# A change to a kernel

A Trainium2 kernel in Tile for eight cores. Each change is traced through the code before it is run; then its result is given, and at the end why.

## The inputs

From the reference program:

~~~python
D_MODEL = 1024
BATCH = 1
SEQ = 256
DEPTH = 1
HEAD_DIM = 64
A_HEADS = D_MODEL // (2 * HEAD_DIM)
A_KV_HEADS = 2
A_GROUP = A_HEADS // A_KV_HEADS
A_WIDTH = A_HEADS * HEAD_DIM
A_KV_WIDTH = A_KV_HEADS * HEAD_DIM
WINDOW = 128
B_HEADS = D_MODEL // (2 * HEAD_DIM)
B_WIDTH = B_HEADS * HEAD_DIM
MOBA_BLOCK = 256
MOBA_TOPK = 3
MOBA_CHUNK = 64
N_BUCKETS = 32
MAX_DISTANCE = 128
DN_ALPHA = (2.0 * DEPTH) ** 0.25
DN_BETA = (8.0 * DEPTH) ** -0.25
LN_EPS = 1e-5
NEG = -1e30
ATTN_SCALE = HEAD_DIM ** -0.5
IN_SIZES = (A_WIDTH, A_KV_WIDTH, A_KV_WIDTH, A_WIDTH,
            B_WIDTH, B_WIDTH, B_WIDTH, B_WIDTH,
            D_MODEL, D_MODEL)
IN_TOTAL = sum(IN_SIZES)
kernel_name = "hybrid_swa_sink_moba_gated_deepnorm"
_drawn_inputs = setup_float32
def setup_float32(seed: int = 0) -> dict:
    key = jax.random.key(0)
    ks = jax.random.split(key, 20)
    x = jax.random.normal(ks[0], (BATCH, SEQ, D_MODEL), jnp.float32)
    col_scale = (1.0, 1.0, DN_BETA, 1.0, 1.0, 1.0, DN_BETA, 1.0, 1.0, 1.0)
    blocks = [jax.random.normal(ks[1 + i], (DEPTH, D_MODEL, n), jnp.float32) * (D_MODEL ** -0.5 * s)
              for i, (n, s) in enumerate(zip(IN_SIZES, col_scale))]
    w_in = jnp.concatenate(blocks, axis=-1)
    b_gate = 0.1 * jax.random.normal(ks[11], (DEPTH, 2 * D_MODEL), jnp.float32)
    sinks = 0.5 * jax.random.normal(ks[12], (DEPTH, A_HEADS), jnp.float32)
    rel_table = 0.5 * jax.random.normal(ks[13], (N_BUCKETS, A_HEADS + B_HEADS), jnp.float32)
    w_out_a = jax.random.normal(ks[14], (DEPTH, A_WIDTH, D_MODEL), jnp.float32) * (A_WIDTH ** -0.5 * DN_BETA)
    w_out_b = jax.random.normal(ks[15], (DEPTH, B_WIDTH, D_MODEL), jnp.float32) * (B_WIDTH ** -0.5 * DN_BETA)
    w_out = jax.random.normal(ks[16], (DEPTH, D_MODEL, D_MODEL), jnp.float32) * (D_MODEL ** -0.5 * DN_BETA)
    ln_gamma = 1.0 + 0.01 * jax.random.normal(ks[17], (DEPTH, D_MODEL), jnp.float32)
    ln_beta = 0.01 * jax.random.normal(ks[18], (DEPTH, D_MODEL), jnp.float32)
    return {"x": x, "w_in": w_in, "b_gate": b_gate, "sinks": sinks, "rel_table": rel_table,
            "w_out_a": w_out_a, "w_out_b": w_out_b, "w_out": w_out,
            "ln_gamma": ln_gamma, "ln_beta": ln_beta}
def setup_float32(seed=0):
    import zlib
    import numpy as np
    out = dict(_drawn_inputs(seed))
    spreads = {}
    factors = {'b_gate': 8.0,
     'sinks': 8.0,
     'rel_table': 8.0,
     'w_out_a': 4.368,
     'w_out_b': 4.12,
     'w_out': 3.023,
     'ln_gamma': 5.739,
     'ln_beta': 5.802}
    for name, (base, spread) in spreads.items():
        noise = np.random.default_rng([zlib.crc32(name.encode()), seed]).standard_normal(out[name].shape)
        drawn = base * np.exp(spread * noise) if base else spread * noise
        out[name] = __import__('jax').numpy.asarray(drawn.astype(out[name].dtype))
    for name, factor in factors.items():
        out[name] = (out[name] * factor).astype(out[name].dtype)
    return out
def setup_inputs():
    return {k: jnp.asarray(v).astype(jnp.bfloat16) for k, v in setup_float32(0).items()}
~~~

## The kernel

This version passes the check below.

~~~python
import math
import numpy as np
import concourse.bass as bass
from concourse import mybir
BF = mybir.dt.bfloat16
F32 = mybir.dt.float32
ACT = mybir.ActivationFunctionType
ALU = mybir.AluOpType
AX = mybir.AxisListType
CORES = ("core_a", "core_b", "hbm")
QUAD = ("core_b", "hbm")
GROUPS = [list(range(8))]
NEG = -1e30
ALPHA = 2.0 ** 0.25
LN_EPS = 1e-5
UW = 385
C_SEL4, C_SELT, C_MEAN, C_HOT = 0, 128, 384, 512
def input_shard_spec():
    return {
        "rel_table": (None, CORES),
        "b_gate": (None, CORES),
        "sinks": (None, QUAD),
        "w_out_a": (None, None, QUAD),
        "w_out_b": (None, None, QUAD),
        "w_out": (None, QUAD, None),
    }
def _bucket(n):
    n = np.maximum(n, 0)
    nf = np.maximum(n, 1).astype(np.float32)
    large = 16 + (np.log(nf / np.float32(16)) / np.float32(math.log(8.0)) * np.float32(16)).astype(np.int32)
    large = np.minimum(large, 31)
    return np.where(n < 16, n, large)
def _constants():
    import ml_dtypes
    bf = np.zeros((128, C_HOT + 2 * UW), np.float32)
    p = np.arange(128)
    for g in range(4):
        bf[g, C_SEL4:C_SEL4 + 128] = p % 4 == g
    for g in range(4):
        for a in range(16):
            bf[p % 16 == a, C_SELT + 128 * (a // 8) + 32 * g + 4 * (a % 8) + g] = 1.0
    bf[:, C_MEAN:C_MEAN + 128] = -1.0 * (p[:, None] % 16 == p[None, :] % 64 // 4)
    dist = 255 - np.arange(UW)
    b = _bucket(dist)
    for s in range(UW - 1):
        for h in range(2):
            if dist[s] >= 0:
                bf[b[s], C_HOT + h * UW + s] = 1.0
            if dist[s] < 0 or (h == 0 and dist[s] >= 128):
                bf[32, C_HOT + h * UW + s] = NEG
    bf[32, C_HOT + 2 * UW - 1] = NEG
    f = ((p[:, None] % 64 // 4) == (p[None, :] % 64 // 4)) / 1024.0
    return bf.astype(ml_dtypes.bfloat16), f.astype(np.float32)
def kernel(tc, ins, outs):
    nc = tc.nc
    x = ins["x"][0]
    w_in = ins["w_in"][0]
    out = outs[0][0]
    cbf_np, cf_np = _constants()
    cbf_d = nc.inline_tensor(cbf_np, name="cbf")
    cf_d = nc.inline_tensor(cf_np, name="cf32")
    with tc.sbuf_pool(name="sb", bufs=1) as sb, tc.psum_pool(name="ps", bufs=1) as psp, tc.manual_schedule():
        def T(shape, dtype, name):
            return sb.tile(shape, dtype, name=name)
        def P(bank, name, shape=(128, 512), dtype=F32):
            return psp.tile(list(shape), dtype, name=name, tag=f"bank{bank}")
        yall = T([128, 8, 256], BF, "yall")
        acc = T([128, 2056], BF, "acc")
        fall = T([128, 8, 256], BF, "fall")
        HALF = [slice(0, 64), slice(64, 128)]
        CS = [slice(0, 512), slice(512, 1024)]
        PIECES = [slice(0, 512), slice(512, 1024), slice(1024, 1540), slice(1540, 1796), slice(1796, 2052)]
        GS = [slice(32 * g, 32 * g + 32) for g in range(4)]
        pid = nc.sync.partition_id()
        tab = T([33, 2], BF, "tab")
        xs = T([128, 2, 1024], BF, "xs")
        cbf = T([128, C_HOT], BF, "cbf_s")
        hot = T([33, 2 * UW], BF, "hot")
        sk = T([2, 1], BF, "sk")
        ident = T([128, 128], BF, "ident")
        anti = T([128, 128], BF, "anti")
        nc.scalar.dma_start(out=xs[:, 0, :], in_=x[0:128, :])
        nc.scalar.dma_start(out=hot[:], in_=cbf_d[0:33, C_HOT:])
        nc.scalar.dma_start(out=xs[:, 1, :], in_=x[128:256, :])
        nc.gpsimd.dma_start(out=tab[0:32, :], in_=ins["rel_table"][:, :])
        nc.gpsimd.dma_start(out=sk[:], in_=ins["sinks"].rearrange("o h -> h o"))
        sel4 = cbf[0:4, C_SEL4:C_SEL4 + 128]
        warm = T([128, 512], BF, "warm")
        onesq = T([128, 128], BF, "onesq")
        nc.gpsimd.memset(onesq[:], 1.0)
        nc.gpsimd.affine_select(ident[:], onesq[:], pattern=[[1, 128]], compare_op=ALU.is_equal, fill=0.0, base=0, channel_multiplier=-1)
        nc.gpsimd.affine_select(anti[:], onesq[:], pattern=[[1, 128]], compare_op=ALU.is_equal, fill=0.0, base=-127, channel_multiplier=1)
        nc.vector.memset(warm[:], 0.0)
        nc.vector.memset(tab[32:33, :], 1.0)
        head = T([2, 2, 128], BF, "head")
        nc.gpsimd.affine_select(head[:], onesq[0:2, 0:128].unsqueeze(1).to_broadcast([2, 2, 128]), pattern=[[1, 2], [0, 128]], compare_op=ALU.is_equal, fill=0.0, base=0, channel_multiplier=-1)
        warm2 = T([128, 1], F32, "warm2")
        nc.scalar.activation(warm2[:], warm[:, 0:1], ACT.Exp)
        wq = T([128, 8, 8, 64], BF, "wq")
        wsrc = w_in.rearrange("(k p) c -> p k c", p=128)
        bgall = T([1, 256], BF, "bgall")
        b2 = pid // 4
        b1 = (pid // 2) % 2
        b21 = (b2 + b1) // 2
        b20 = (b2 + pid % 2) // 2
        QA, QB, KA, KB, ZA, ZB, VA, VB = range(8)
        ALLK = slice(0, 8)
        def load(slot, start, ks=ALLK, n=1):
            nc.sync.dma_start(out=wq[:, ks, slot:slot + n, :].rearrange("p k s c -> p k (s c)"), in_=wsrc[:, ks, bass.ds(start, 64 * n)])
        kcol = 512 + 1280 * b2 + 64 * b1 + 192 * b21 + 128 * b20
        vcol = kcol + 128 + 384 * b2
        qcol = 128 * pid + 768 * b2
        load(QA, qcol, slice(0, 4), 2)
        load(QA, qcol, slice(4, 8), 2)
        load(KA, kcol, slice(0, 5))
        load(KB, kcol + 64 * b2, slice(0, 5))
        load(KA, kcol, slice(5, 8))
        load(KB, kcol + 64 * b2, slice(5, 8))
        w_ps = P(7, "w_ps")
        def keep_warm(n):
            for i in range(n):
                nc.tensor.matmul(w_ps[:], lhsT=warm[:, 0:128], rhs=warm[:], start=True, stop=True)
        pid_pe = nc.tensor.partition_id()
        keep_warm(3)
        xT = T([128, 8, 256], BF, "xT")
        XS = [slice(0, 5), slice(5, 8)]
        xps = [[P(2 * a + b, f"xp{a}{b}", (128, XS[b].stop - XS[b].start, 128), BF) for b in range(2)] for a in range(2)]
        def transposed_x(a, b):
            for kk in range(XS[b].start, XS[b].stop):
                nc.tensor.transpose(xps[a][b][:, kk - XS[b].start, :], xs[:, a, 128 * kk:128 * kk + 128], ident[:])
            ts = slice(128 * a, 128 * a + 128)
            if b == 0:
                nc.vector.tensor_copy(xT[:, XS[b], ts], xps[a][b][:])
            else:
                nc.scalar.copy(xT[:, XS[b], ts], xps[a][b][:])
        transposed_x(0, 0)
        nc.gpsimd.dma_start(out=bgall[:], in_=ins["b_gate"][:, :])
        ub = T([2, UW], BF, "ub")
        hank = T([128, 2, 256], BF, "hank")
        up = P(4, "u_ps")
        nc.tensor.matmul(up[0:2, 0:UW], lhsT=tab[:], rhs=hot[:, bass.ds(pid_pe // 4 * UW, UW)], start=True, stop=True)
        nc.scalar.copy(ub[:], up[0:2, 0:UW])
        transposed_x(0, 1)
        skm = T([2, 1], BF, "skm")
        zcol = 768 + 1536 * b2 + 128 * pid
        for s in range(2):
            src = ub[s:s + 1, :]
            win = bass.AP(tensor=src.tensor, offset=src.offset, ap=[src.ap[0], [1, 128], [1, 256]])
            (nc.gpsimd if s == 0 else nc.sync).dma_start(out=hank[:, s, :], in_=win)
        nc.vector.tensor_tensor(skm[:], ub[:, UW - 1:UW], sk[:], ALU.add)
        load(ZA, zcol, slice(0, 4), 2)
        load(ZA, zcol, slice(4, 8), 2)
        load(VA, vcol)
        load(VB, vcol + 64 * b2)
        wg = T([128, 8, 256], BF, "wg")
        for ks in (slice(0, 4), slice(4, 8)):
            nc.sync.dma_start(out=wg[:, ks, :], in_=wsrc[:, ks, bass.ds(3328 + 256 * pid, 256)])
        wo = T([128, 4, 256], BF, "wo")
        with tc.If(pid < 4) as cmp:
            nc.sync.dma_start(out=wo[:], in_=ins["w_out_a"][0].rearrange("(j p) c -> p j c", p=128))
        with cmp.Else():
            nc.sync.dma_start(out=wo[:], in_=ins["w_out_b"][0].rearrange("(j p) c -> p j c", p=128))
        wout = T([128, 2, 1024], BF, "wout")
        wos = ins["w_out"][0].rearrange("(b p) c -> p b c", p=128)
        nc.sync.dma_start(out=wout[:, :, CS[0]], in_=wos[:, :, CS[0]])
        transposed_x(1, 0)
        transposed_x(1, 1)
        with tc.collective(
            replica_groups=GROUPS,
            shared_outs=[yall[HALF[0]], yall[HALF[1]], *[acc[:, c] for c in PIECES], *[fall[g] for g in GS]],
            sems=10,
        ) as cc:
            def proj(slot, name, bank):
                ps = P(bank, name)
                for k in range(8):
                    nc.tensor.matmul(ps[:, 0:256], lhsT=wq[:, k, slot:slot + 2, :].rearrange("p s c -> p (s c)"), rhs=xT[:, k, :], start=(k == 0), stop=(k == 7))
                return ps
            qT = T([128, 256], BF, "qT")
            kT = T([128, 256], BF, "kT")
            sps = [[P(4, "s_ps0", (128, 257)), P(5, "s_ps1", (128, 257))], [P(2, "r_ps0", (128, 129)), P(3, "r_ps1", (128, 129))]]
            SW = [[257, 257], [129, 129]]
            BN = [256, 128]
            def scores_bias(s, b):
                n = BN[b]
                nc.tensor.matmul(sps[b][s][:, 0:n], lhsT=anti[:], rhs=hank[:, s, 256 - n:256], start=True, stop=False)
            def scores_qk(s, b):
                hs, n = HALF[s], BN[b]
                qs = slice(128, 256) if b == 0 else slice(0, 128)
                nc.tensor.matmul(sps[b][s][:, 0:n], lhsT=qT[hs, qs], rhs=kT[hs, 0:n], start=False, stop=True)
            nm = [T([128, 2], F32, f"nm{s}") for s in range(2)]
            pr = [[T([128, SW[b][s]], BF, f"pr{b}{s}") for s in range(2)] for b in range(2)]
            sm = [T([128, 2], F32, f"sm{s}") for s in range(2)]
            def softmax_max(s, b):
                nc.vector.tensor_reduce(nm[s][:, b:b + 1], sps[b][s][:], axis=AX.X, op=ALU.max, negate=True)
            def softmax_exp(s, b):
                nc.scalar.activation(pr[b][s][:], sps[b][s][:], ACT.Exp, bias=nm[s][:, b:b + 1], scale=1.0, accum_out=sm[s][:, b:b + 1])
            dg = [T([128, 2, 128], BF, f"dg{s}") for s in range(2)]
            ri = [T([128, 2], F32, f"ri{s}") for s in range(2)]
            def softmax_diag(s, b):
                nc.vector.reciprocal(ri[s][:, b:b + 1], sm[s][:, b:b + 1])
                nc.vector.tensor_scalar(dg[s][:, b, :], ident[:], ri[s][:, b:b + 1], 0.5, ALU.mult, ALU.mult)
            q_ps = P(6, "q_ps")
            for t in range(2):
                for k in range(8):
                    nc.tensor.matmul(q_ps[:, 128 * t:128 * t + 128], lhsT=wq[:, k, QA:QB + 1, :].rearrange("p s c -> p (s c)"), rhs=xT[:, k, 128 * t:128 * t + 128], start=(k == 0), stop=(k == 7))
            nc.scalar.mul(qT[:], q_ps[:, 0:256], 0.125)
            for b in range(2):
                for s in range(2):
                    nc.tensor.matmul(sps[b][s][:, BN[b]:BN[b] + 1], lhsT=head[:, s, :], rhs=skm[:], start=True, stop=True)
            hb_ps = P(7, "hb_ps")
            hb = T([128, 2], F32, "hb")
            for j in range(2):
                nc.tensor.matmul(hb_ps[:, j:j + 1], lhsT=bgall[:, 128 * j:128 * j + 128], rhs=onesq[0:1, 0:1], start=True, stop=True)
            nc.scalar.mul(hb[:], hb_ps[:, 0:2], 0.5)
            kps = [P(0, "k_ps0", (128, 128)), P(1, "k_ps1", (128, 128))]
            for k in range(8):
                for t in range(2):
                    nc.tensor.matmul(kps[t][:], lhsT=wq[:, k, KA:KB + 1, :].rearrange("p s c -> p (s c)"), rhs=xT[:, k, 128 * t:128 * t + 128], start=(k == 0), stop=(k == 7))
            nc.vector.tensor_copy(kT[:, 0:128], kps[0][:])
            nc.scalar.copy(kT[:, 128:256], kps[1][:])
            for b in range(2):
                for s in range(2):
                    scores_bias(s, b)
            for b in range(2):
                for s in range(2):
                    scores_qk(s, b)
            for s in range(2):
                for b in range(2):
                    softmax_max(s, b)
                    softmax_exp(s, b)
            z_ps = proj(ZA, "z_ps", 1)
            zt = T([128, 256], F32, "zt")
            tps = [P(2, "t_ps0"), P(3, "t_ps1")]
            vps = [P(6, "v_psa"), P(0, "v_psb")]
            yps = [P(4, "y_ps0"), P(5, "y_ps1")]
            pt = [T([128, 384], BF, f"pt{s}") for s in range(2)]
            V = T([128, 2, 2, 64], BF, "V")
            sz = T([128, 256], BF, "sz")
            yT = T([128, 256], BF, "yT")
            def transposed_p(s):
                nc.tensor.matmul(tps[s][:, 128:256], lhsT=pr[0][s][:, 0:128], rhs=dg[s][:, 0, :], start=True, stop=True)
                nc.tensor.matmul(tps[s][:, 256:384], lhsT=pr[0][s][:, 128:256], rhs=dg[s][:, 0, :], start=True, stop=True)
                nc.tensor.matmul(tps[s][:, 0:128], lhsT=pr[1][s][:, 0:128], rhs=dg[s][:, 1, :], start=True, stop=True)
            def values(s):
                for t in range(2):
                    for k in range(8):
                        nc.tensor.matmul(vps[s][:, 64 * t:64 * t + 64], lhsT=xT[:, k, 128 * t:128 * t + 128], rhs=wq[:, k, VA + s, :], start=(k == 0), stop=(k == 7))
            def copied_v(s):
                nc.vector.tensor_copy(V[:, s], vps[s][:, 0:128].rearrange("p (t c) -> p t c", t=2))
            def attended(s):
                hs = HALF[s]
                nc.tensor.matmul(yps[s][hs, 0:256], lhsT=V[:, s, 0, :], rhs=pt[s][:, 0:256], start=True, stop=False)
                nc.tensor.matmul(yps[s][hs, 128:256], lhsT=V[:, s, 1, :], rhs=pt[s][:, 256:384], start=False, stop=True)
            def sent(s):
                hs = HALF[s]
                nc.vector.tensor_tensor(yT[hs, :], yps[s][hs, 0:256], sz[hs, :], ALU.mult)
                inc = cc.remote_dma_broadcast_einops(yall[hs], yT[hs, :], remote_sem=cc.sems[s], repeat="R p f -> S p R f")
                cc.wait_inc(cc.sems[s], inc, acquire=[yall[hs]])
            gt = T([128, 2, 256], F32, "gt")
            gps = [P(1, "g_ps0"), P(6, "g_ps1")]
            def gates(j, ks):
                for k in ks:
                    nc.tensor.matmul(gps[j][:, 0:256], lhsT=wg[:, k, 128 * j:128 * j + 128], rhs=xT[:, k, :], start=(k == 0), stop=(k == 7))
            def opened(j):
                nc.scalar.activation(gt[:, j, :], gps[j][:, 0:256], ACT.Tanh, bias=hb[:, j:j + 1], scale=0.5)
            for s in range(2):
                for b in range(2):
                    softmax_diag(s, b)
            nc.scalar.activation(zt[:], z_ps[:, 0:256], ACT.Tanh, scale=0.5)
            for s in range(2):
                values(s)
                transposed_p(s)
                nc.scalar.copy(pt[s][:], tps[s][:, 0:384])
            copied_v(0)
            nc.vector.scalar_tensor_tensor(sz[:], zt[:], 1.0, z_ps[:, 0:256], ALU.add, ALU.mult)
            copied_v(1)
            attended(0)
            sent(0)
            gates(0, range(0, 1))
            attended(1)
            sent(1)
            xr = T([128, 256], BF, "xr")
            nc.vector.tensor_copy(wout[64:65, 0:1, 512:513], yT[64:65, 0:1])
            nc.sync.dma_start(out=wout[:, :, CS[1]], in_=wos[:, :, CS[1]])
            nc.sync.dma_start(out=xr[:], in_=x[bass.ds(pid * 32, 32), :].rearrange("t (g c) -> (t g) c", g=4))
            cf = T([128, 128], F32, "cf_s")
            gb = T([4, 2, 256], BF, "gb")
            nc.gpsimd.dma_start(out=gb[:, 0, :], in_=ins["ln_gamma"][0].rearrange("(g c) -> g c", g=4))
            nc.gpsimd.dma_start(out=gb[:, 1, :], in_=ins["ln_beta"][0].rearrange("(g c) -> g c", g=4))
            nc.gpsimd.dma_start(out=cbf[:], in_=cbf_d[:, 0:C_HOT])
            nc.gpsimd.dma_start(out=cf[:], in_=cf_d[:])
            gates(0, range(1, 8))
            opened(0)
            early = P(7, "early", (128, 1))
            nc.tensor.matmul(early[:], lhsT=wo[:, 0, 0:128], rhs=wo[:, 0, 0:1], start=True, stop=True)
            gates(1, range(8))
            opened(1)
            warm3 = T([128, 1], F32, "warm3")
            nc.scalar.activation(warm3[:], warm2[:], ACT.Sqrt)
            o_ps = [[P(2, "o00"), P(3, "o01")], [P(4, "o10"), P(5, "o11")]]
            mg = T([128, 2, 2, 128], BF, "mg")
            PB = {(0, 0): 0, (0, 512): 1, (0, 768): 7, (1, 0): 6, (1, 256): 4, (1, 512): 2, (1, 768): 3}
            def tile_of(ap, t):
                return ap.rearrange("p (s t a) -> p t s a", t=2, a=16)[:, t]
            def rows(ap):
                return ap.rearrange("p (s a) -> p s a", a=16)
            def projected(base):
                for t in range(2):
                    for cb in range(2):
                        for j in range(4):
                            nc.tensor.matmul(o_ps[t][cb][:, 0:128], lhsT=wo[:, j, 128 * cb:128 * cb + 128], rhs=tile_of(yall[:, base + j, :], t), start=(j == 0), stop=(j == 3))
            ws0 = T([128, 2], F32, "ws0")
            wjunk = T([128, 512], BF, "wjunk")
            nc.vector.tensor_reduce(ws0[:], wout[:, :, CS[0]], axis=AX.X, op=ALU.add)
            with tc.If(pid_pe < 4) as cmp:
                projected(0)
            with cmp.Else():
                projected(4)
            for t in range(2):
                for cb in range(2):
                    nc.vector.scalar_tensor_tensor(rows(mg[:, cb, t]), tile_of(gt[:, cb, :], t), 1.0, rows(o_ps[t][cb][:, 0:128]), ALU.add, ALU.mult)
            pb = T([128, 2056], BF, "pb")
            nc.gpsimd.memset(pb[:, 1024:1028], 0.0)
            kscale = 0.5 / ALPHA
            def partial(t, lo, n, evict):
                dst = P(PB[t, lo], f"p{t}_{lo}", (128, n))
                for cb in range(2):
                    nc.tensor.matmul(dst[:], lhsT=mg[:, cb, t], rhs=wout[:, cb, lo:lo + n], start=(cb == 0), stop=(cb == 1))
                to = pb[:, 1028 * t + lo:1028 * t + lo + n]
                if evict is nc.scalar:
                    nc.scalar.mul(to, dst[:], kscale)
                else:
                    nc.vector.tensor_scalar(to, dst[:], kscale, None, ALU.mult)
            ws = T([128, 4], F32, "ws")
            wsb = T([128, 2], BF, "wsb")
            nc.vector.tensor_reduce(ws[:, 2:3], wout[:, 0, CS[1]], axis=AX.X, op=ALU.add)
            nc.scalar.activation(wjunk[:], wout[:, 1, CS[1]], ACT.Identity, accum_out=ws[:, 3:4])
            partial(0, 0, 512, nc.scalar)
            partial(0, 512, 256, nc.vector)
            partial(0, 768, 256, nc.scalar)
            nc.vector.tensor_tensor(wsb[:], ws0[:], ws[:, 2:4], ALU.add)
            partial(1, 0, 256, nc.vector)
            partial(1, 256, 256, nc.scalar)
            mp_ps = P(5, "mp_ps", (128, 2))
            for t in range(2):
                for cb in range(2):
                    nc.tensor.matmul(mp_ps[:, t:t + 1], lhsT=mg[:, cb, t], rhs=wsb[:, cb:cb + 1], start=(cb == 0), stop=(cb == 1))
            nc.vector.tensor_scalar(pb[:, 1024:1026], mp_ps[:], kscale / 1024, None, ALU.mult)
            partial(1, 512, 256, nc.vector)
            partial(1, 768, 256, nc.scalar)
            def exchanged(i):
                return cc.remote_dma_broadcast_einops(acc[:, PIECES[i]], pb[:, PIECES[i]], remote_sem=cc.sems[max(1 + i, 2)], rearrange="R (S a) c -> S (R a) c")
            inc = exchanged(0) + exchanged(1)
            cc.wait_inc(cc.sems[2], inc, acquire=[acc[:, c] for c in PIECES[:2]])
            for i in range(2, 5):
                cc.wait_inc(cc.sems[1 + i], exchanged(i), acquire=[acc[:, PIECES[i]]])
            gb_ps = P(0, "gb_ps")
            nc.tensor.matmul(gb_ps[:], lhsT=sel4, rhs=gb[:].rearrange("p a c -> p (a c)"), start=True, stop=True)
            gbb = T([128, 2, 256], BF, "gbb")
            xsum = T([128, 2], F32, "xsum")
            epst = T([128, 1], F32, "epst")
            nc.gpsimd.memset(xsum[:], 0.0)
            nc.gpsimd.memset(epst[:], LN_EPS / (ALPHA * ALPHA))
            for t in range(2):
                h = HALF[t]
                nc.vector.tensor_reduce(xsum[h, t:t + 1], xr[h, :], axis=AX.X, op=ALU.add, negate=True)
            nc.scalar.copy(gbb[:], gb_ps[:])
            fps = [[P(5, "f0a", (128, 256)), P(7, "f0b", (128, 256))], [P(6, "f1a", (128, 256)), P(4, "f1b", (128, 256))]]
            def reduced(t, lhsT, rhs, start, stop):
                for copy in range(2):
                    for half in range(2):
                        base = 64 * (t ^ copy) + 32 * half
                        nc.tensor.matmul(fps[t][copy][base:base + 32, :], lhsT=lhsT(half), rhs=rhs, start=start, stop=stop, tile_position=(0, base))
            def residual(t):
                reduced(t, lambda half: ident[:, 64 * t + 32 * half:64 * t + 32 * half + 32], xr[:], True, False)
            def received(t):
                for g in range(4):
                    lo = 1028 * t + 256 * g
                    reduced(t, lambda half: cbf[:, C_SELT + 128 * half + 32 * g:C_SELT + 128 * half + 32 * g + 32], acc[:, lo:lo + 256], False, g == 3)
            TS = [slice(0, 64), slice(64, 128)]
            nm_ps = P(2, "nm_ps", (128, 2))
            e_ps = [P(1, "e_ps0", (128, 1)), P(3, "e_ps1", (128, 1))]
            sq = T([128, 256], F32, "sq")
            ssq, sd, rs = [[T([128, 1], F32, f"{n}{t}") for t in range(2)] for n in ("ssq", "sd", "rs")]
            negm = T([128, 2], F32, "negm")
            zc = T([128, 256], F32, "zc")
            fin = T([128, 256], BF, "fin")
            od = out.rearrange("(r t i a) (g c) -> t i (a g) r c", t=2, i=2, a=8, g=4)
            def squared(t):
                p, u = TS[t], TS[1 - t]
                nc.scalar.activation(sq[p, :], fps[t][0][p, :], ACT.Square, bias=negm[p, t:t + 1], scale=1.0, accum_out=ssq[t][p, :])
                nc.tensor.matmul(e_ps[t][u, :], lhsT=cf[p, u], rhs=ssq[t][p, :], start=True, stop=True, tile_position=(64 * t, 64 - 64 * t))
            def centred(t):
                u = TS[1 - t]
                nc.vector.scalar_tensor_tensor(zc[u, :], fps[t][1][u, :], negm[u, t:t + 1], gbb[u, 0, :], ALU.add, ALU.mult)
            def finished(t):
                u = TS[1 - t]
                nc.scalar.activation(sd[t][u, :], e_ps[t][u, :], ACT.Sqrt, bias=epst[u, :], scale=1.0)
                nc.vector.reciprocal(rs[t][u, :], sd[t][u, :])
                nc.vector.scalar_tensor_tensor(fin[u, :], zc[u, :], rs[t][u, :], gbb[u, 1, :], ALU.mult, ALU.add)
                for i in range(2):
                    ps = GS[2 * (1 - t) + i]
                    inc = cc.remote_dma_broadcast_einops(fall[ps], fin[ps, :], remote_sem=cc.sems[6 + 2 * t + i], repeat="R p f -> S p R f")
                    cc.wait_inc(cc.sems[6 + 2 * t + i], inc, acquire=[fall[ps]])
            nc.tensor.matmul(nm_ps[:], lhsT=cf[:], rhs=xsum[:], start=True, stop=False)
            residual(0)
            residual(1)
            received(0)
            nc.tensor.matmul(nm_ps[:], lhsT=cbf[:, C_MEAN:C_MEAN + 128], rhs=acc[:, 1024:1026], start=False, stop=True)
            nc.vector.tensor_copy(negm[:], nm_ps[:])
            received(1)
            squared(0)
            squared(1)
            centred(0)
            centred(1)
            finished(0)
            finished(1)
            for t in range(2):
                for i in range(2):
                    nc.sync.dma_start(out=od[t, i], in_=fall[GS[2 * (1 - t) + i], :, :])
~~~

## The check

Each version is built for the chip and then run in the instruction-level simulator with its race detector on. The run must end, and the outputs must be finite and agree with the reference within bounds. A version can fail by a data race, a semaphore race, a deadlock, NaN or inf, wrong values, a read of memory that it has not written, or a refusal by the build. The simulator fills memory that was never written with NaN and refuses most reads of bytes that still belong to an earlier tile. Tile gives a tile its slot at its first write; tiles of one tag take their slots in the order in which the code first writes them, while other ready work may be reordered; a deadlock over slots is found when the kernel is built. The race detector takes semaphore waits and drains, with what follows from them, as order. Queue order serves between TensorE's matmuls and transposes, except in the row-tile case below; on another engine it does not order a compute instruction's write after an earlier compute instruction's read, whatever the distance. It also counts as data races, when nothing orders them, two engines on one PSUM bank and 32-partition quadrant, reads included; two matmuls from different row tiles of one tiling mode into one bank and quadrant; and two Pool instructions in which different Q7 cores both read or both write the same 16 partitions, the cores being counted from each operand's start partition. A wait on an engine's compute instruction covers its earlier compute instructions. Most reads of SBUF or PSUM bytes last written under another tensor's name are refused, padding included.

## Change 1, to the kernel above

~~~diff
--- before.py
+++ after.py
@@ -39,7 +39,7 @@
     for g in range(4):
         for a in range(16):
             bf[p % 16 == a, C_SELT + 128 * (a // 8) + 32 * g + 4 * (a % 8) + g] = 1.0
-    bf[:, C_MEAN:C_MEAN + 128] = -1.0 * (p[:, None] % 16 == p[None, :] % 64 // 4)
+    bf[:, C_MEAN:C_MEAN + 128] = -1.0 / 1024.0 * (p[:, None] % 16 == p[None, :] % 64 // 4)
     dist = 255 - np.arange(UW)
     b = _bucket(dist)
     for s in range(UW - 1):
@@ -69,7 +69,10 @@
         fall = T([128, 8, 256], BF, "fall")
         HALF = [slice(0, 64), slice(64, 128)]
         CS = [slice(0, 512), slice(512, 1024)]
-        PIECES = [slice(0, 512), slice(512, 1024), slice(1024, 1540), slice(1540, 1796), slice(1796, 2052)]
+        SUMS = 1536
+        PIECES = [slice(0, 512), slice(512, 1024), slice(1024, SUMS), slice(SUMS, SUMS + 264), slice(SUMS + 264, SUMS + 520)]
+        def column(t, lo):
+            return lo if t == 0 else 512 + lo if lo >= 512 else SUMS + 8 + lo
         GS = [slice(32 * g, 32 * g + 32) for g in range(4)]
         pid = nc.sync.partition_id()
         tab = T([33, 2], BF, "tab")
@@ -310,8 +313,9 @@
                         for j in range(4):
                             nc.tensor.matmul(o_ps[t][cb][:, 0:128], lhsT=wo[:, j, 128 * cb:128 * cb + 128], rhs=tile_of(yall[:, base + j, :], t), start=(j == 0), stop=(j == 3))
             ws0 = T([128, 2], F32, "ws0")
-            wjunk = T([128, 512], BF, "wjunk")
+            wsb = T([128, 2], BF, "wsb")
             nc.vector.tensor_reduce(ws0[:], wout[:, :, CS[0]], axis=AX.X, op=ALU.add)
+            nc.vector.tensor_copy(wsb[:], ws0[:])
             with tc.If(pid_pe < 4) as cmp:
                 projected(0)
             with cmp.Else():
@@ -320,34 +324,36 @@
                 for cb in range(2):
                     nc.vector.scalar_tensor_tensor(rows(mg[:, cb, t]), tile_of(gt[:, cb, :], t), 1.0, rows(o_ps[t][cb][:, 0:128]), ALU.add, ALU.mult)
             pb = T([128, 2056], BF, "pb")
-            nc.gpsimd.memset(pb[:, 1024:1028], 0.0)
+            nc.gpsimd.memset(pb[:, SUMS + 6:SUMS + 8], 0.0)
+            epst = T([128, 1], F32, "epst")
+            nc.gpsimd.memset(epst[:], LN_EPS / (ALPHA * ALPHA))
             kscale = 0.5 / ALPHA
             def partial(t, lo, n, evict):
                 dst = P(PB[t, lo], f"p{t}_{lo}", (128, n))
                 for cb in range(2):
                     nc.tensor.matmul(dst[:], lhsT=mg[:, cb, t], rhs=wout[:, cb, lo:lo + n], start=(cb == 0), stop=(cb == 1))
-                to = pb[:, 1028 * t + lo:1028 * t + lo + n]
+                to = pb[:, column(t, lo):column(t, lo) + n]
+                total = rowsum[:, 2 * ((lo - 512) // 256) + t:2 * ((lo - 512) // 256) + t + 1] if lo >= 512 else None
                 if evict is nc.scalar:
-                    nc.scalar.mul(to, dst[:], kscale)
+                    nc.scalar.activation(to, dst[:], ACT.Copy, scale=kscale, accum_out=total)
+                elif total is None:
+                    nc.vector.tensor_scalar(to, dst[:], kscale, None, ALU.mult)
                 else:
-                    nc.vector.tensor_scalar(to, dst[:], kscale, None, ALU.mult)
-            ws = T([128, 4], F32, "ws")
-            wsb = T([128, 2], BF, "wsb")
-            nc.vector.tensor_reduce(ws[:, 2:3], wout[:, 0, CS[1]], axis=AX.X, op=ALU.add)
-            nc.scalar.activation(wjunk[:], wout[:, 1, CS[1]], ACT.Identity, accum_out=ws[:, 3:4])
+                    nc.vector.tensor_scalar(to, dst[:], kscale, 0.0, ALU.mult, ALU.add, accum_out=total)
+            rowsum = T([128, 4], F32, "rowsum")
             partial(0, 0, 512, nc.scalar)
             partial(0, 512, 256, nc.vector)
             partial(0, 768, 256, nc.scalar)
-            nc.vector.tensor_tensor(wsb[:], ws0[:], ws[:, 2:4], ALU.add)
-            partial(1, 0, 256, nc.vector)
-            partial(1, 256, 256, nc.scalar)
+            partial(1, 512, 256, nc.vector)
+            partial(1, 768, 256, nc.scalar)
             mp_ps = P(5, "mp_ps", (128, 2))
             for t in range(2):
                 for cb in range(2):
                     nc.tensor.matmul(mp_ps[:, t:t + 1], lhsT=mg[:, cb, t], rhs=wsb[:, cb:cb + 1], start=(cb == 0), stop=(cb == 1))
-            nc.vector.tensor_scalar(pb[:, 1024:1026], mp_ps[:], kscale / 1024, None, ALU.mult)
-            partial(1, 512, 256, nc.vector)
-            partial(1, 768, 256, nc.scalar)
+            partial(1, 0, 256, nc.vector)
+            nc.vector.tensor_scalar(pb[:, SUMS + 4:SUMS + 6], mp_ps[:], kscale, None, ALU.mult)
+            nc.vector.tensor_copy(pb[:, SUMS:SUMS + 4], rowsum[:])
+            partial(1, 256, 256, nc.scalar)
             def exchanged(i):
                 return cc.remote_dma_broadcast_einops(acc[:, PIECES[i]], pb[:, PIECES[i]], remote_sem=cc.sems[max(1 + i, 2)], rearrange="R (S a) c -> S (R a) c")
             inc = exchanged(0) + exchanged(1)
@@ -357,13 +363,8 @@
             gb_ps = P(0, "gb_ps")
             nc.tensor.matmul(gb_ps[:], lhsT=sel4, rhs=gb[:].rearrange("p a c -> p (a c)"), start=True, stop=True)
             gbb = T([128, 2, 256], BF, "gbb")
-            xsum = T([128, 2], F32, "xsum")
-            epst = T([128, 1], F32, "epst")
-            nc.gpsimd.memset(xsum[:], 0.0)
-            nc.gpsimd.memset(epst[:], LN_EPS / (ALPHA * ALPHA))
-            for t in range(2):
-                h = HALF[t]
-                nc.vector.tensor_reduce(xsum[h, t:t + 1], xr[h, :], axis=AX.X, op=ALU.add, negate=True)
+            xsum = T([128, 1], F32, "xsum")
+            nc.vector.tensor_reduce(xsum[:], xr[:], axis=AX.X, op=ALU.add, negate=True)
             nc.scalar.copy(gbb[:], gb_ps[:])
             fps = [[P(5, "f0a", (128, 256)), P(7, "f0b", (128, 256))], [P(6, "f1a", (128, 256)), P(4, "f1b", (128, 256))]]
             def reduced(t, lhsT, rhs, start, stop):
@@ -373,10 +374,10 @@
                         nc.tensor.matmul(fps[t][copy][base:base + 32, :], lhsT=lhsT(half), rhs=rhs, start=start, stop=stop, tile_position=(0, base))
             def residual(t):
                 reduced(t, lambda half: ident[:, 64 * t + 32 * half:64 * t + 32 * half + 32], xr[:], True, False)
-            def received(t):
-                for g in range(4):
-                    lo = 1028 * t + 256 * g
-                    reduced(t, lambda half: cbf[:, C_SELT + 128 * half + 32 * g:C_SELT + 128 * half + 32 * g + 32], acc[:, lo:lo + 256], False, g == 3)
+            def received(t, gs):
+                for g in gs:
+                    lo = column(t, 256 * g)
+                    reduced(t, lambda half: cbf[:, C_SELT + 128 * half + 32 * g:C_SELT + 128 * half + 32 * g + 32], acc[:, lo:lo + 256], False, g == 3 - 2 * t)
             TS = [slice(0, 64), slice(64, 128)]
             nm_ps = P(2, "nm_ps", (128, 2))
             e_ps = [P(1, "e_ps0", (128, 1)), P(3, "e_ps1", (128, 1))]
@@ -402,13 +403,16 @@
                     ps = GS[2 * (1 - t) + i]
                     inc = cc.remote_dma_broadcast_einops(fall[ps], fin[ps, :], remote_sem=cc.sems[6 + 2 * t + i], repeat="R p f -> S p R f")
                     cc.wait_inc(cc.sems[6 + 2 * t + i], inc, acquire=[fall[ps]])
-            nc.tensor.matmul(nm_ps[:], lhsT=cf[:], rhs=xsum[:], start=True, stop=False)
             residual(0)
             residual(1)
-            received(0)
-            nc.tensor.matmul(nm_ps[:], lhsT=cbf[:, C_MEAN:C_MEAN + 128], rhs=acc[:, 1024:1026], start=False, stop=True)
+            received(0, range(4))
+            for t in range(2):
+                nc.tensor.matmul(nm_ps[:, t:t + 1], lhsT=cf[TS[t], :], rhs=xsum[TS[t], :], start=True, stop=False)
+            received(1, (2, 3))
+            for i in range(3):
+                nc.tensor.matmul(nm_ps[:], lhsT=cbf[:, C_MEAN:C_MEAN + 128], rhs=acc[:, SUMS + 2 * i:SUMS + 2 * i + 2], start=False, stop=(i == 2))
             nc.vector.tensor_copy(negm[:], nm_ps[:])
-            received(1)
+            received(1, (0, 1))
             squared(0)
             squared(1)
             centred(0)
~~~

### Trace

1. The hunks, in order.
 - `C_MEAN` becomes `-1.0 / 1024.0` times the same 0/1 pattern.
 - `SUMS = 1536`, new `PIECES`, and a `column(t, lo)` helper set the layout of `pb` and `acc`.
 - `wjunk` goes; `wsb` is now a bf16 copy of `ws0` alone.
 - The memset of `pb` moves to columns 1542:1544, and `epst` is written earlier.
 - `partial` gains `accum_out` into `rowsum`; `ws` and its two reductions go; the t=1 pieces are reordered (banks 2, 3, mp in 5, then 6, 4).
 - `xsum` shrinks to [128, 1] with one reduction.
 - `received` takes a group list and stops at `g == 3 - 2 * t`.
 - The `nm_ps` matmuls become two K=64 matmuls, one per column, then three K=128 matmuls over `acc`.

2. Layout. The pieces are 0:512, 512:1024, 1024:1536, 1536:1800 and 1800:2056, which tile all 2056 columns without gap or overlap. `column(0, lo)` is lo. `column(1, 512)` is 1024, `column(1, 768)` is 1280, `column(1, 0)` is 1544 and `column(1, 256)` is 1800. Piece 3 holds the eight sum columns 1536:1544 plus 1544:1800. Everything is in bounds.

3. Is every sent column of `pb` written? 0:512, 512:768 and 768:1024 come from t=0; 1024:1280, 1280:1536, 1544:1800 and 1800:2056 from t=1. `rowsum` fills 1536:1540, `mp_ps` fills 1540:1542, and `nc.gpsimd.memset(pb[:, SUMS + 6:SUMS + 8], 0.0)` fills 1542:1544. No byte is sent unwritten.

4. Does `rowsum` have all four columns? The index is `2 * ((lo - 512) // 256) + t`: (0,512) gives 0, (1,512) gives 1, (0,768) gives 2, (1,768) gives 3. Two come from VectorE and two from ScalarE, into disjoint columns. All four partials precede `nc.vector.tensor_copy(pb[:, SUMS:SUMS + 4], rowsum[:])` in the code, and Tile makes that copy wait for the ScalarE ones. `rowsum` is bound before the first call of `partial`.

5. Operands of the accumulating forms. `nc.scalar.activation(to, dst[:], ACT.Copy, scale=kscale, accum_out=total)` reads one PSUM bank and writes SBUF, with an fp32 accumulator. `tensor_scalar` uses `0.0, ALU.mult, ALU.add`, so the added constant is harmless and add gives the row sum. For (0, 0) `total` is None, and (1, 256) likewise. The accumulators are fp32. How the builder treats the pairing is not printed; nothing shown forbids it.

6. Bank turnover with the new order. p1_512 takes bank 2 after o00, p1_768 takes bank 3 after o01, mp_ps takes bank 5 after o11, p1_0 takes bank 6 after g_ps1, and p1_256 takes bank 4 after o10. Every predecessor's last reader is either `opened(1)` or the `mg` products, all issued before the partials. The VectorE order (0,512), (1,512), (1,0), mp, rowsum and the ScalarE order (0,0), (0,768), (1,768), (1,256) wait only on TensorE work issued before them. No slot cycle forms.

7. Exchange. `exchanged(0) + exchanged(1)` still use sems[2], and i = 2, 3, 4 use sems 3, 4, 5 with their own waits. The later reads match: `received(1, (2, 3))` reads 1024:1536, piece 2; the mean matmuls read 1536:1542, piece 3; `received(1, (0, 1))` reads 1544:2056, pieces 3 and 4. Each piece is acquired beforehand. The stop flag for t=1 falls on g == 1, the last group issued, which is consistent.

8. Arithmetic of the mean. Columns 1536+t, 1538+t and 1540+t carry the 512:768, 768:1024 and 0:512 sums scaled by `kscale`, and -1/1024 is exact in bf16. The intended total is right, provided that the residual part from `xsum` is added.

9. Now the residual part. The loop issues `nc.tensor.matmul(nm_ps[:, t:t + 1], lhsT=cf[TS[t], :], rhs=xsum[TS[t], :], start=True, stop=False)`. At t=0 the operands lie on partitions 0:64, so the matmul sits on the row tile at 0; at t=1 they lie on 64:128, the row tile at 64. Both have M=128, so both use the 64-row by 128-column mode and write all four quadrants of bank 2, in columns 0 and 1. Does anything order them? They are adjacent on TensorE and both need only `xsum`, `cf` and the slot, which the first has already waited for. Queue order is what remains, and the check excludes it across row tiles. The Trainium skill's PSUM page says that different row tiles cannot access the same bank at one time, that software must synchronise them, and that two such writes into one bank × quadrant raise a collision, with silently wrong sums at one or two columns. The disjoint columns do not help, since the conflict is by bank and quadrant. This is a data race.

10. Could neighbouring code separate them? `received(0, range(4))` precedes both and `received(1, (2, 3))` follows both. Nothing stands between the t=0 and t=1 trips. By contrast `scores_qk` puts its two row tiles into separate banks (4 and 5, 2 and 3), and `e_ps` uses banks 1 and 3. The deleted matmul used all 128 rows of `cf` and a two-column `xsum`, hence a single row tile.

11. A second fault in the same lines. The t=1 matmul has `start=True`. The skill's PSUM page says that this clears the written bits over the whole 2 KiB bank in the quadrants written. Column 0's bits therefore go clear while its group is open. The following `matmul(nm_ps[:], ..., start=False)` with i=0 then overwrites column 0 and adds to column 1. The t=0 mean loses its residual sum of x. A mean of 1024 unit normals is about 0.03, so the numerical error is real but small.

12. Remaining places. `squared`, `centred` and `finished` are untouched. `xsum` is fully written by one 128-partition reduction of `xr`, which its DMA fills, so dropping its memset leaves no unwritten byte. `epst` is still written before `finished`. SBUF shrinks by `wjunk` and `ws`.

13. Weighing. The unordered pair of row-tile matmuls in bank 2 is present on every schedule, and the race detector names exactly that case. The lost column-0 residual is certain too, but its size is modest. The forecast is a data race on `nm_ps`, with wrong values as the runner-up.

Verdict before the run: it fails with a data race (chance of passing: 5 in 100).

### Result

The version failed with a data race.

~~~text
concourse.bass_interp.WorkerRaceCondition: Worker process crashed during simulation: 1 (exit code 1), 3 (exit code 1), 4 (exit code 1), 5 (exit code 1), 6 (exit code 1), 7 (exit code 1)
Worker 1 raised bass_rust.PsumBankConflict: PSUM bank conflict (core 0): PE WRITE(nm_ps_499) and the earlier PE WRITE(nm_ps_499) both use PSUM bank 3, partitions 0-31, and nothing orders them: the earlier instruction is PE instruction #385 and engine PE is only synchronized with PE instructions through #334. PSUM collision: two Tensor Engine matmuls from different row tiles (stationary operands at SBUF partitions 0 and 64, tiling mode 64x128) write the same PSUM bank quadrant (partitions 0-127 and 0-127) without ordering. The PE array runs different row tiles of one tiling mode concurrently; o [cut]
Prior Instruction I-536 :  PE Matmult wait:S[DVE_88]>=36 out=[dt.float32@nm_ps_499_set:[[2, 128], [1, 1]]] in=[dt.float32@xsum_492_set:[[1, 64], [1, 1]], dt.float32@cf_s_367_set:[[128, 64], [1, 128]]] start_tensor_calc=True stop_tensor_calc=False tile_size=(64, 128) tile_position=(0, 0)  layer=timed_kernel
Current Instruction I-537 :  PE Matmult out=[dt.float32@nm_ps_499_set+1:[[2, 128], [1, 1]]] in=[dt.float32@xsum_492_set+64:[[1, 64], [1, 1]], dt.float32@cf_s_367_set+8192:[[128, 64], [1, 128]]] start_tensor_calc=True stop_tensor_calc=False tile_size=(64, 128) tile_position=(64, 0)  layer=timed_kernel
Prior Instruction Traceback:
File "kernel.py", line 410, in kernel
nc.tensor.matmul(nm_ps[:, t:t + 1], lhsT=cf[TS[t], :], rhs=xsum[TS[t], :], start=True, stop=False)
Current Instruction Traceback:
File "kernel.py", line 410, in kernel
~~~

## Trying a fix

Step 9 found this fault: I-536 and I-537 are its two `nm_ps` matmuls, row tiles 0 and 64 in mode 64x128, reported on bank 3. Step 11's second `start=True` must go too. One K=128 matmul over a zero-filled, two-column `xsum` cures both; no other printed pair shares a bank so.

~~~diff
--- before.py
+++ after.py
@@ -364,6 +364,9 @@
             nc.tensor.matmul(gb_ps[:], lhsT=sel4, rhs=gb[:].rearrange("p a c -> p (a c)"), start=True, stop=True)
             gbb = T([128, 2, 256], BF, "gbb")
-            xsum = T([128, 1], F32, "xsum")
-            nc.vector.tensor_reduce(xsum[:], xr[:], axis=AX.X, op=ALU.add, negate=True)
+            xsum = T([128, 2], F32, "xsum")
+            nc.gpsimd.memset(xsum[:], 0.0)
+            for t in range(2):
+                h = HALF[t]
+                nc.vector.tensor_reduce(xsum[h, t:t + 1], xr[h, :], axis=AX.X, op=ALU.add, negate=True)
             nc.scalar.copy(gbb[:], gb_ps[:])
             fps = [[P(5, "f0a", (128, 256)), P(7, "f0b", (128, 256))], [P(6, "f1a", (128, 256)), P(4, "f1b", (128, 256))]]
@@ -407,6 +410,5 @@
             residual(1)
             received(0, range(4))
-            for t in range(2):
-                nc.tensor.matmul(nm_ps[:, t:t + 1], lhsT=cf[TS[t], :], rhs=xsum[TS[t], :], start=True, stop=False)
+            nc.tensor.matmul(nm_ps[:], lhsT=cf[:], rhs=xsum[:], start=True, stop=False)
             received(1, (2, 3))
             for i in range(3):
~~~

The residual now enters both columns through one full-row matmul, so no second row tile touches the bank and no second start clears column 0. The three following matmuls also use all 128 rows and accumulate in queue order. The zero fill costs four more bytes per partition and repeats the original code. The main risk left is the untested numerical result of the new `accum_out` sums, whose layout and scale agree by count. Chance of passing: 88 in 100.

The patched version passed the check.

The run confirms that with one full-row `start=True` matmul the version passes, with values within bounds, though it was not run on a chip. It cures the fault and gives up the single 128-partition reduction of `xr`. In the forecast, "The zero fill costs four more bytes per partition" is false: it is the second column that adds four bytes per partition to the shape of `xsum`, and the fill adds none.

## Why change 1 failed

The rule stands in the check and in the Trainium skill's PSUM page: matmuls from different row tiles of one mode may not write one bank × quadrant unordered, disjoint columns included. Before the change, `lhsT=cf[:], rhs=xsum[:]` used one row tile for both columns, with zeros in the off-halves.

A chip could be harmed: the same page measured silently wrong sums at 1-2 fp32 columns per matmul, and each of these writes one.

The trace in hindsight. The forecast was right, and step 9 decided it. Its "all four quadrants of bank 2", and "in bank 2" in step 13, are false as physical numbers: the message says PSUM bank 3, and 2 is only the number in the tag `bank2`. The bank numbers in steps 6 and 10 are numbers in tags too. The finding is unaffected.

Step 6's "wait only on TensorE work issued before them" is false as to the copy of `rowsum`, which also waits for the ScalarE accumulators, as step 4 says. These come before it in the code, so there is still no slot cycle.

Step 11's second fault holds by the PSUM page. No run shows it, as the race came first, and the patched version lacks it, having one `start=True` matmul over both columns.

Step 5 left the builder's treatment of `accum_out` open. The patched version keeps those lines and passes, so that doubt is settled, and the sum layout and the new bank order pass with them.

Step 12's "SBUF shrinks by `wjunk` and `ws`" is false as to `ws`: the new `rowsum` has the same shape and dtype, so dropping `ws` saves nothing net. The verdict does not rest on it.

To carry over. When one matmul is split into matmuls on different row tiles of one mode, here K=64 on rows 0:64 and 64:128, check that no two of them write the same PSUM bank and quadrant unordered, even at different columns. Check also that a later `start=True` does not clear an earlier one's open group.
